# A change to a kernel

A Trainium2 kernel in raw Bass. Each change is traced through the code before it is run; then its result is given, and at the end why.

## The inputs

From the reference program:

~~~python
D_MODEL = 1024
BATCH = 1
SEQ = 1024
DEPTH = 2
Q_BLOCK = 128
NEG_INF = -1e30
MLA_HEADS = 8
MLA_Q_LORA = 256
MLA_KV_LORA = 128
MLA_NOPE_DIM = 64
MLA_ROPE_DIM = 32
MLA_V_DIM = 64
MLA_QK_DIM = MLA_NOPE_DIM + MLA_ROPE_DIM
ROPE_THETA = 10000.0
CONV_CHANNELS = 512
CONV_WIDTH = 31
MIX0_IN = MLA_Q_LORA + MLA_KV_LORA + MLA_ROPE_DIM + 2 * CONV_CHANNELS
MIX0_OUT = MLA_HEADS * MLA_V_DIM + CONV_CHANNELS
NSA_HEADS = 16
NSA_KV_GROUPS = 2
NSA_HEADS_PER_GROUP = NSA_HEADS // NSA_KV_GROUPS
NSA_HEAD_DIM = 64
NSA_KV_WIDTH = NSA_KV_GROUPS * NSA_HEAD_DIM
NSA_IN = NSA_HEADS * NSA_HEAD_DIM + 6 * NSA_KV_WIDTH + 3 * NSA_HEADS
CMP_BLOCK = 32
CMP_STRIDE = 16
CMP_HIDDEN = 128
SLC_BLOCK = 64
SLC_TOP_N = 8
WINDOW = 256
FORCE_SCORE = 1e4
MOE_GROUPS = 4
MOE_EXPERTS_PER_GROUP = 8
MOE_EXPERTS = MOE_GROUPS * MOE_EXPERTS_PER_GROUP
MOE_TOP_K = 2
MOE_HIDDEN = 256
MOE_ROW_BLOCK = 128
kernel_name = "hybrid_mla_conformer_nsa_hmoe"
~~~

The reference program's inputs, by name, type and shape:

~~~text
x: float32 [1, 1024, 1024]
positions: int32 [1, 1024]
norm_mix: float32 [2, 1024]
norm_ffn: float32 [2, 1024]
mix0_w_in: float32 [1, 1024, 1440]
mla_q_a_norm: float32 [1, 256]
mla_w_uq: float32 [1, 256, 768]
mla_kv_a_norm: float32 [1, 128]
mla_w_ukv: float32 [1, 128, 1024]
mla_q_norm: float32 [1, 96]
mla_k_norm: float32 [1, 96]
conv_dw_w: float32 [1, 31, 512]
conv_dw_b: float32 [1, 512]
conv_ln_g: float32 [1, 512]
conv_ln_b: float32 [1, 512]
mix0_w_out: float32 [1, 1024, 1024]
nsa_w_in: float32 [1, 1024, 1840]
nsa_q_norm: float32 [1, 64]
nsa_k_norm_cmp: float32 [1, 64]
nsa_k_norm_slc: float32 [1, 64]
nsa_k_norm_win: float32 [1, 64]
nsa_cmp_pe_k: float32 [1, 32, 64]
nsa_cmp_w1_k: float32 [1, 2048, 128]
nsa_cmp_w2_k: float32 [1, 128, 64]
nsa_cmp_pe_v: float32 [1, 32, 64]
nsa_cmp_w1_v: float32 [1, 2048, 128]
nsa_cmp_w2_v: float32 [1, 128, 64]
nsa_w_out: float32 [1, 1024, 1024]
moe_router_group: float32 [2, 1024, 4]
moe_router_group_b: float32 [2, 4]
moe_router_expert: float32 [2, 1024, 32]
moe_router_expert_b: float32 [2, 32]
moe_w_gate: float32 [2, 32, 1024, 256]
moe_w_up: float32 [2, 32, 1024, 256]
moe_w_down: float32 [2, 32, 256, 1024]
~~~

## The kernel

This version passes the check below. Parts that the changes do not touch are left out, as marked.

~~~python
from contextlib import ExitStack
import numpy as np
import concourse.bass as bass
from concourse import mybir
F32 = mybir.dt.float32
I32 = mybir.dt.int32
U32 = mybir.dt.uint32
ALU = mybir.AluOpType
ACT = mybir.ActivationFunctionType
X_AXIS = mybir.AxisListType.X
P = 128
SEQ = 1024
TILES = SEQ // P
TILE_ORDER = (0, 7, 1, 6, 2, 5, 3, 4)
D = 1024
CHUNKS = D // P
BANK = 512
# ... lines 18 to 21 left out
Q_LORA = 256
KV_LORA = 128
NOPE = 64
ROPE = 32
HALF = ROPE // 2
V_DIM = 64
QK = NOPE + ROPE
LATENT = Q_LORA + KV_LORA + ROPE
CONV = 512
CONV_TILES = CONV // P
TAPS = 31
MIX0_IN = LATENT + 2 * CONV
ROPE_THETA = 10000.0
class Phase:
# ... lines 36 to 45 left out
    def ps(self, name, shape=(P, BANK)):
        return self.stack.enter_context(self.nc.psum_tensor(f"{self.name}_{name}", list(shape), F32))
    def sem(self, name):
        s = self.stack.enter_context(self.nc.semaphore(f"{self.name}_{name}"))
        Phase.numbers.append(s.num)
        return s
def clear_semaphores(nc):
    numbers = sorted(set(Phase.numbers))
    ends = [n for n in numbers if n + 1 not in numbers]
    for first, last in zip([n for n in numbers if n - 1 not in numbers], ends):
        nc.gpsimd.sem_clear(range(first, last + 1))
# ... lines 57 to 60 left out
        self.eng, self.sem, self.n = eng, sem, 0
# ... lines 62 to 64 left out
        self.eng.wait_ge(self.sem, self.n)
def over(ap, shape):
    return ap.broadcast_to(list(shape))
SMALL_ROWS = TILES + 3 * (CONV // P) + LATENT // P
# ... lines 69 to 78 stand in the diff
    row = TILES
    for name in ("conv_dw_b", "conv_ln_g", "conv_ln_b", "mla_q_a_norm", "mla_kv_a_norm"):
# ... lines 81 to 90 stand in the diff
        mean = ph.sb("mean", [P, TILES])
        rstd = ph.sb("rstd", [P, TILES])
        turn = [ph.ps(f"turn{i}") for i in range(6)]
        small_ps = ph.ps("small")
        (zeroed, ident_ready, squared, own, mean_ready, rstd_ready, rows_ready, turned, copied_act, copied_dve, cast,
         small_turned) = (ph.sem(n) for n in (
             "zeroed", "ident", "squared", "own", "mean", "rstd", "rows", "turned", "copied_act", "copied_dve", "cast",
             "small_turned"))
        WIDE = CONV_TILES * TAPS
        def bank(t, half):
            return turn[(2 * t + half) % 6][:, :]
        with nc.Block() as block:
# ... lines 103 to 110 left out
            def _(pe):
                def turn_rows(t):
                    pe.wait_ge(rows_ready, t + 1)
                    if t >= 3:
                        pe.wait_ge(copied_act, t - 2)
                        pe.wait_ge(copied_dve, t - 2)
# ... lines 117 to 120 left out
                def turn_small():
                    pe.wait_ge(small_here, 16 * SMALL_LOADS)
                    pe.wait_ge(cast, 1)
                    for ct in range(CONV_TILES):
# ... lines 125 to 135 stand in the diff
                    act.wait_ge(x_here[t], 16)
                    if t >= 2:
                        act.wait_ge(squared, t - 1)
                    act.activation(square[:, t % 2, :], x_rows[:, t, :], ACT.Square, accum_out=total[:, t:t + 1]).then_inc(squared, 1)
# ... lines 140 to 142 left out
                def copy_half(t):
                    act.wait_ge(turned, t + 1)
                    act.activation(h_cols[:, 0:4, t * P:(t + 1) * P], bank(t, 0).rearrange("p (c n) -> p c n", c=4),
                                   ACT.Copy).then_inc(copied_act, 1)
# ... lines 147 to 156 left out
            def _(dve):
# ... lines 158 to 162 left out
                def scale(t):
                    dve.wait_ge(x_here[t], 16)
                    dve.wait_ge(rstd_ready, t + 1)
                    if t == 0:
                        dve.wait_ge(gain_here, 16)
# ... lines 168 to 171 left out
                def copy_half(t):
                    dve.wait_ge(turned, t + 1)
                    dve.tensor_copy(h_cols[:, 4:8, t * P:(t + 1) * P],
                                    bank(t, 1).rearrange("p (c n) -> p c n", c=4)).then_inc(copied_dve, 1)
                def copy_small():
                    dve.wait_ge(small_turned, 1)
                    dve.tensor_copy(taps[:, :, :].rearrange("p c j -> p (c j)"), small_ps[:, 0:WIDE])
                    dve.tensor_copy(small_cols[:, :], small_ps[:, WIDE:WIDE + SMALL_ROWS])
                statistic(0)
                for t in range(TILES):
# ... lines 182 to 186 left out
                    if t == TILES - 4:
                        dve.wait_ge(small_here, 16 * SMALL_LOADS)
# ... lines 189 to 191 left out
PAD = TAPS - 1
PE_TAPS = 12
DVE_TAPS = TAPS - PE_TAPS
FIRST_TILES = CONV_TILES - 1
def conv_tap(dve, j, ct, gated, taps, bias, conv, tapped, done):
    to = conv[:, CONV_TILES, :] if j % 2 else conv[:, ct, :]
    shifted, w = gated[ct][:, j:j + SEQ], taps[:, ct, j:j + 1]
    if done >= 2:
        dve.wait_ge(tapped, done - 1)
    if j == 0:
        ins = dve.tensor_scalar(to, shifted, w, bias[:, ct:ct + 1], ALU.mult, ALU.add)
# ... lines 203 to 206 left out
    ins.then_inc(tapped, 1)
def conv_sum(dve, ct, conv, tapped, done):
    dve.wait_ge(tapped, done)
# ... lines 210 to 223 stand in the diff
            ph.sem(n) for n in ("padded", "projected", "sig", "glu", "tapped", "freq", "angles", "ang_own"))
        lat_done, lat_copied, lat_summed = ph.sem("lat_done"), ph.sem("lat_copied"), ph.sem("lat_summed")
        with nc.Block() as block:
# ... lines 227 to 231 left out
            def _(pe):
                def unit(u):
                    ct, half = u // HALVES, u % HALVES
# ... lines 235 to 241 stand in the diff
                    last.then_inc(projected, 1)
                def latent(t):
                    if t >= 2:
                        pe.wait_ge(lat_copied, t - 1)
                    for c in range(CHUNKS):
# ... lines 247 to 254 stand in the diff
                unit(6)
                unit(7)
                for t in range(4, TILES):
                    latent(t)
            @block.scalar
            def _(act):
                def sigmoid(u):
# ... lines 262 to 264 left out
                    act.activation(sig[:, u % 2, :], gate[u % 3][:, :], ACT.Sigmoid).then_inc(sig_ready, 1)
                def latent(t):
                    act.wait_ge(lat_done, t + 1)
                    for part, (lo, hi) in enumerate(((0, Q_LORA), (Q_LORA, Q_LORA + KV_LORA))):
                        if t:
                            act.wait_ge(lat_summed, 2 * t + part - 1)
                        act.activation(junk[:, lo:hi], lat[t % 2][:, lo:hi], ACT.Square,
                                       accum_out=lat_sum[:, part, t:t + 1]).then_inc(lat_summed, 1)
                    act.activation(latents[:, t, :], lat[t % 2][:, 0:LATENT], ACT.Copy).then_inc(lat_copied, 1)
                for j in range(PE_TAPS):
                    at = DVE_TAPS + j
                    act.activation(diag[:, j, :], ident[:, :], ACT.Copy, scale=taps[:, CONV_TILES - 1, at:at + 1])
                act.wait_ge(angles, 2)
                act.activation(sin[:, :, :], ang, ACT.Sin)
                act.activation(cos[:, :, :], shifted, ACT.Sin)
# ... lines 280 to 288 left out
            def _(dve):
# ... lines 290 to 309 left out
                def glu(u):
                    ct, half = u // HALVES, u % HALVES
                    dve.wait_ge(sig_ready, u + 1)
                    dve.tensor_tensor(gated[ct][:, PAD + half * BANK:PAD + (half + 1) * BANK],
                                      val[u % 3][:, :], sig[:, u % 2, :], ALU.mult).then_inc(glu_ready, 1)
                for ct in range(CONV_TILES):
                    dve.memset(gated[ct][:, 0:PAD], 0.0).then_inc(padded, 1)
# ... lines 317 to 321 left out
                for ct in range(FIRST_TILES):
                    dve.wait_ge(glu_ready, HALVES * (ct + 1))
# ... lines 324 to 330 left out
def project_out(nc, name, layer, o_cols, w_view, x_rows, early_w, early_here, ident, logits, h_dram, x_kept, A, held, mask_room=None,
                h_room=None):
    HALVES = D // BANK
# ... lines 334 to 339 left out
    with Phase(nc, name) as ph:
# ... lines 341 to 343 left out
        gain_cols = ph.sb("gain_cols", [P, CHUNKS])
# ... lines 345 to 355 left out
        w_here = (early_here, ph.sem("w_here"))
        (gain_here, route_here, weighted, done, added, squared, own, mean_ready, rstd_ready, rows_ready, turned, copied_act,
         copied_dve, logits_done, logits_ready) = (ph.sem(n) for n in (
# ... lines 359 to 362 left out
        with nc.Block() as block:
            @block.sync
            def _(sp):
                sp.dma_start(gain_cols[:, :], A["norm_ffn"][layer].rearrange("(p c) -> p c", c=CHUNKS)).then_inc(route_here, 16)
                load_router(nc, layer, route_w, route_bias, route_here, A)
                sp.dma_start(late_w[:, :, :], w_view[:, :, BANK:]).then_inc(w_here[1], 16)
                sp.dma_start(gain[:, :], A["norm_ffn"][layer].partition_broadcast(P)).then_inc(gain_here, 16)
# ... lines 370 to 395 left out
            def _(pe):
                def project(t, h):
                    n = PLACE[t, h]
                    if t == 0:
                        pe.wait_ge(w_here[h], 16)
# ... lines 401 to 406 left out
                def turn_x(t):
                    pe.wait_ge(added, PLACE[t, 1] + 1)
                    if t:
                        pe.wait_ge(copied_act, t)
                        pe.wait_ge(copied_dve, t)
# ... lines 412 to 415 left out
                def weigh(t):
                    pe.wait_ge(copied_act, t + 1)
                    pe.wait_ge(copied_dve, t + 1)
# ... lines 419 to 438 left out
            def _(act):
                def copy_half(t):
# ... lines 441 to 443 left out
                    act.activation(x_cols[:, t % 2, 0:4, :].rearrange("p c n -> p (c n)"), turn[0][:, :],
                                   ACT.Copy).then_inc(copied_act, 1)
# ... lines 446 to 462 left out
            def _(dve):
# ... lines 464 to 468 left out
                def copy_half(t):
# ... lines 470 to 472 left out
                    dve.tensor_copy(x_cols[:, t % 2, 4:8, :].rearrange("p c n -> p (c n)"), turn[1][:, :]).then_inc(copied_dve, 1)
# ... lines 474 to 478 left out
                def scale(t):
                    dve.wait_ge(rstd_ready, t + 1)
                    if t == 0:
                        dve.wait_ge(gain_here, 16)
# ... lines 483 to 516 left out
def mla_inputs(nc, latents, lat_sum, q_cols, k_cols, v_rows, conv, gated, taps, conv_bias, conv_out_cols, ln_g, ln_b,
               w_uq, w_ukv, lat_gain, qk_gain, gain_cols, here, sin, cos, causal, ident, ones):
    HEADS2 = 2 * MLA_HEADS
    UP = MLA_HEADS * QK
    HALVES = SEQ // BANK
# ... lines 522 to 525 left out
    FOLDS = HALVES
    diag = tap_diagonals(conv_out_cols)
    with Phase(nc, "mlain") as ph:
        lat_rstd = ph.sb("lat_rstd", [P, 2, TILES])
        lat_cols = ph.sb("lat_cols", [P, 2, 3, P])
        qk = ph.sb("qk", [P, 2, HEADS2, QK])
        sq = ph.sb("sq", [P, 2, HEADS2, QK])
# ... lines 533 to 537 left out
        q_up = ph.ps("q_up", (P, 2 * BANK))
        kv_up = ph.ps("kv_up", (P, 2 * BANK))
        lat_turn = ph.ps("lat_turn")
        conv_ps = ph.ps("conv_ps")
        turn = [ph.ps(f"turn{i}") for i in range(2)]
        (folded, own, lat_rstd_ready, lat_ready, lat_turned, lat_copied, up_done, qk_copied, rope_copied, squared, reduced,
         mean_ready, rstd_ready, scaled, qk_ready, turned, out_act, causal_set, tapped, sum_ready, centred, conv_squared,
         conv_own, conv_mean, conv_rooted, conv_scaled, affine, conv_sig) = (ph.sem(n) for n in (
# ... lines 546 to 552 stand in the diff
            return slice(h * BANK, (h + 1) * BANK)
# ... lines 554 to 559 stand in the diff
                pool.tensor_scalar(w_ukv[:, :], w_ukv[:, :], lat_gain[:, 2:3], 1.0, ALU.mult, ALU.mult).then_inc(folded, 1)
                for n, (angle, half) in enumerate(((cos, 0), (sin, 1), (sin, 0), (cos, 1))):
                    lo = NOPE + half * HALF
# ... lines 563 to 569 stand in the diff
                    pool.tensor_copy(qk[:, t % 2, MLA_HEADS:, NOPE:],
                                     over(latents[:, t:t + 1, Q_LORA + KV_LORA:], (P, MLA_HEADS, ROPE))
                                     ).then_inc(rope_copied, 1)
                    if t == 1:
# ... lines 574 to 578 left out
            def _(pe):
                def turn_latent(t):
# ... lines 581 to 583 left out
                    for c in range(3):
                        last = pe.transpose(lat_turn[:, c * P:(c + 1) * P], latents[:, t, c * P:(c + 1) * P], ident[:, :])
                    last.then_inc(lat_turned, 1)
                def up(t):
# ... lines 588 to 590 left out
                    for lo, hi in ((0, BANK), (BANK, UP)):
                        for c in range(2):
                            last = pe.matmul(q_up[:, lo:hi], lat_cols[:, t % 2, c, :], w_uq[:, c, lo:hi], start=(c == 0), stop=(c == 1))
# ... lines 594 to 600 left out
                def columns(t):
                    pe.wait_ge(qk_ready, t + 1)
                    for g in range(GROUPS):
# ... lines 604 to 606 left out
                        for j in range(4):
                            last = pe.transpose(turn[n % 2][0:QK, j * P:(j + 1) * P], qk[:, t % 2, 4 * g + j, :], ident[:, :])
# ... lines 609 to 613 left out
                def conv_taps(h, lo, hi):
                    for j in range(lo, hi):
                        at = DVE_TAPS + j + h * BANK
                        last = pe.matmul(conv_ps[:, :], diag[:, j, :], gated[LAST][:, at:at + BANK],
                                         start=(j == 0), stop=(j == PE_TAPS - 1))
                    if hi == PE_TAPS:
# ... lines 620 to 626 stand in the diff
                    up(t)
                    if t + 1 < TILES:
                        turn_latent(t + 1)
                    if t == 1:
# ... lines 631 to 633 left out
                    if t == 5:
                        pe.wait_ge(centred, CONV_TILES)
                        conv_sums(conv, 1)
# ... lines 637 to 641 left out
                    if t == 4:
                        pe.wait_ge(tapped, DVE_TAPS + FOLDS + 1)
                        conv_sums(conv, 0)
# ... lines 645 to 649 left out
            def head_columns(n):
# ... lines 651 to 653 left out
                return to[0:QK, h:h + 4, t * P:(t + 1) * P]
            @block.scalar
            def _(act):
                def scale_latent(t):
                    for p, (lo, hi) in enumerate(((0, Q_LORA), (Q_LORA, Q_LORA + KV_LORA))):
                        act.activation(latents[:, t, lo:hi], latents[:, t, lo:hi], ACT.Copy,
# ... lines 660 to 666 left out
                def take(t):
# ... lines 668 to 670 left out
                    act.activation(qk[:, t % 2, 0:MLA_HEADS, :], q_up[:, 0:UP].rearrange("p (h d) -> p h d", d=QK),
                                   ACT.Copy).then_inc(qk_copied, 1)
                    kv = kv_up[:, :].rearrange("p (h d) -> p h d", d=NOPE + V_DIM)
                    act.wait_ge(up_done, 2 * t + 2)
                    act.activation(qk[:, t % 2, MLA_HEADS:, 0:NOPE], kv[:, :, 0:NOPE], ACT.Copy).then_inc(qk_copied, 1)
                    act.activation(v_rows[:, t, :].rearrange("p (h d) -> p h d", d=V_DIM), kv[:, :, NOPE:],
                                   ACT.Copy).then_inc(qk_copied, 1)
                    act.wait_ge(qk_copied, 3 * t + 2)
                    act.wait_ge(rope_copied, t + 1)
                    if t >= 2:
                        act.wait_ge(qk_ready, t - 1)
                    act.activation(sq[:, t % 2], qk[:, t % 2], ACT.Square).then_inc(squared, 1)
# ... lines 683 to 689 stand in the diff
                        act.wait_ge(turned, n + 1)
                        act.activation(head_columns(n), turn[n % 2][0:QK, :].rearrange("p (h n) -> p h n", h=4),
                                       ACT.Copy, scale=gain_cols[0:QK, side:side + 1]).then_inc(out_act, 1)
                def root(t):
# ... lines 694 to 697 left out
                def conv_square(h):
                    for ct in range(CONV_TILES):
                        act.wait_ge(centred, CONV_TILES * h + ct + 1)
                        act.activation(square[:, ct, part(h)], conv[:, ct, part(h)], ACT.Square).then_inc(conv_squared, 1)
# ... lines 702 to 704 left out
                def conv_swish():
                    act.wait_ge(sum_ready, 2 * HALVES)
                    for n in range(HALVES * CONV_TILES):
                        h, ct = n // CONV_TILES, n % CONV_TILES
                        act.wait_ge(conv_scaled, n + 1)
                        act.activation(conv[:, ct, part(h)], conv[:, ct, part(h)], ACT.Identity,
                                       bias=ln_b[:, ct:ct + 1], scale=ln_g[:, ct:ct + 1]).then_inc(affine, 1)
                        act.wait_ge(affine, n + 1)
                        act.activation(square[:, ct, part(h)], conv[:, ct, part(h)], ACT.Sigmoid).then_inc(conv_sig, 1)
                act.wait_ge(own, 3)
                act.activation(lat_rstd[:, :, :], lat_sum[:, :, :], ACT.Sqrt).then_inc(lat_rstd_ready, 1)
# ... lines 716 to 738 left out
            def _(dve):
                def reduce(t):
# ... lines 741 to 746 left out
                    dve.tensor_scalar(ssum[:, b, :], ssum[:, b, :], 1.0 / QK, RMS_EPS, ALU.mult, ALU.add).then_inc(reduced, 1)
                    dve.wait_ge(reduced, 2 * t + 2)
                    dve.reciprocal(ssum[:, b, :], ssum[:, b, :]).then_inc(mean_ready, 1)
                def rotate(t):
                    b = t % 2
                    steps = 7 * t
                    dve.wait_ge(rstd_ready, t + 1)
                    rows = qk[:, b]
# ... lines 755 to 761 stand in the diff
                    for n, x in enumerate((x1, x2, x1, x2)):
                        dve.tensor_tensor(rot[:, n].rearrange("p (s h) d -> p s h d", s=2),
                                          x.rearrange("p (s h) d -> p s h d", s=2),
                                          over(turns[:, n, :, t, :].unsqueeze(2), (P, 2, MLA_HEADS, HALF)),
# ... lines 766 to 771 left out
                def tap(j):
                    folds = 1 if j >= TAPS_FIRST else 0
                    conv_tap(dve, j, LAST, gated, taps, conv_bias, conv, tapped, j + folds)
                def fold(h, done):
                    to = conv[:, CONV_TILES, part(h)]
                    dve.wait_ge(pe_tapped, h + 1)
# ... lines 778 to 780 left out
                def centre(h):
                    dve.wait_ge(sum_ready, h + 1)
                    for ct in range(CONV_TILES):
                        dve.scalar_tensor_tensor(out=conv[:, ct, part(h)], in0=conv_ps[:, :], scalar=-1.0 / CONV,
                                                 in1=conv[:, ct, part(h)], op0=ALU.mult, op1=ALU.add).then_inc(centred, 1)
                def conv_variance(h):
                    dve.wait_ge(sum_ready, HALVES + h + 1)
                    dve.tensor_scalar(conv_inv[:, part(h)], conv_ps[:, :], 1.0 / CONV, LN_EPS, ALU.mult, ALU.add).then_inc(conv_own, 1)
                    dve.wait_ge(conv_own, h + 1)
                    dve.reciprocal(conv_inv[:, part(h)], conv_inv[:, part(h)]).then_inc(conv_mean, 1)
                def conv_scale(h):
# ... lines 792 to 798 stand in the diff
                dve.reciprocal(lat_sum[:, :, :], lat_sum[:, :, :]).then_inc(own, 1)
                j = 0
                for j in range(TAPS_FIRST):
                    tap(j)
                fold(0, TAPS_FIRST)
                j = TAPS_FIRST
                dve.wait_ge(here, HERE)
                for t in range(TILES):
# ... lines 807 to 818 left out
                    if t == 3:
                        fold(1, DVE_TAPS + 1)
                        conv_sum(dve, LAST, conv, tapped, DVE_TAPS + FOLDS)
# ... lines 822 to 827 left out
                for n in range(HALVES * CONV_TILES):
# ... lines 829 to 831 left out
def attend(nc, name, steps, ident, loads=None, prepare=None, room=None):
    S = len(steps)
    BR = len(steps[0]["branches"])
    SUB = 2 * BR
    LAST = BR - 1
    AHEAD = 3 if BR == 1 else 4
    BUFS = AHEAD + 1
    TURNS = 3
    AT = (0, SEQ)
    WIDE = SEQ + (BR - 1) * WIN_BLOCKS * P
# ... lines 842 to 844 left out
    first = np.cumsum([0] + [len(g) for g in groups]).tolist()
# ... lines 846 to 853 left out
    with Phase(nc, name) as ph:
# ... lines 855 to 859 left out
        bias = ph.sb("bias", [P, BUFS, SUB])
# ... lines 861 to 865 left out
        (scored, masked, bias_ready, exp_done, inv_ready, scaled, turned, copied_act, copied_dve, valued, added) = (
            ph.sem(n) for n in ("scored", "masked", "bias", "exp", "inv", "scaled", "turned", "copied_act",
# ... lines 868 to 873 left out
        def copy_group(eng, op, n, sem):
            s, r, lo, hi = flat[n]
# ... lines 876 to 880 left out
        with nc.Block() as block:
# ... lines 882 to 886 left out
            def _(pe):
                def wait_copied(n):
                    if by_act[n]:
                        pe.wait_ge(copied_act, act_count[n])
                    else:
                        pe.wait_ge(copied_dve, dve_count[n])
                def score(s, r):
# ... lines 894 to 899 left out
                    for lo in range(0, w, BANK):
                        hi = min(lo + BANK, w)
# ... lines 902 to 904 left out
                def turn(n):
                    s, r, lo, hi = flat[n]
# ... lines 907 to 914 left out
                def value(n):
                    s, r, lo, hi = flat[n]
# ... lines 917 to 989 left out
            def _(pool):
                for s in range(S):
                    for i in range(SUB):
# ... lines 993 to 995 left out
                        gate = steps[s]["branches"][r]["gate"]
                        pool.tensor_scalar(part(s, r, h), part(s, r, h), inv[:, s % BUFS, i:i + 1],
                                           1.0 if gate is None else gate[h], ALU.mult, ALU.mult).then_inc(scaled, 1)
            @block.vector
            def _(dve):
                def mask(s, i):
# ... lines 1002 to 1006 left out
                    if s >= BUFS and i == 0:
                        dve.wait_ge(turned, first[s - BUFS + 1])
                    dve.tensor_tensor_reduce(part(s, r, h), scores_of(s, r, h), br["mask"], 1.0, -3e38, ALU.add, ALU.max,
                                             top[:, s % BUFS, i:i + 1]).then_inc(masked, 1)
                def biased(s, r):
                    dve.wait_ge(masked, SUB * s + 2 * (r + 1))
                    b, at = s % BUFS, slice(2 * r, 2 * r + 2)
                    if steps[s]["minus"] is None:
                        dve.tensor_scalar(bias[:, b, at], top[:, b, at], -steps[s]["scale"][0], None, ALU.mult).then_inc(bias_ready, 1)
                    else:
                        dve.tensor_tensor(bias[:, b, at], top[:, b, at], steps[s]["minus"], ALU.mult).then_inc(bias_ready, 1)
# ... lines 1018 to 1021 left out
                def add(s):
                    dve.wait_ge(valued, first[s + 1])
# ... lines 1024 to 1100 left out
PER_GROUP = 8
EXPERTS = GROUPS * PER_GROUP
TOP_K = 2
HIDDEN = 256
LOGITS = GROUPS + EXPERTS
FIXED = GROUPS
WIDE = 18
# ... lines 1108 to 1113 left out
WEIGHT_BUFS = 6
# ... lines 1115 to 1128 left out
def places_of(unit):
    if unit < WIDE:
        return [unit]
    first = WIDE + 2 * (unit - WIDE)
# ... lines 1133 to 1144 left out
def pool_semaphores(nc, layer):
    counts = {"x": ROW_BUFS, "y": 1}
    return {k: [nc.alloc_semaphore(f"pool{layer}_{k}{i}") for i in range(n)] for k, n in counts.items()}
GATE, UP, DOWN = range(3)
class Held:
    def __init__(self, nc, layer, ahead):
        self.stored = [nc.alloc_semaphore(f"held{layer}_stored{i}") for i in range(3)]
        self.x_stored, self.masks_stored = (nc.alloc_semaphore(f"held{layer}_{n}") for n in ("x_stored", "masks_stored"))
        self.w_here = [nc.alloc_semaphore(f"held{layer}_here{i}") for i in range(WEIGHT_BUFS)]
# ... lines 1154 to 1164 left out
def load_expert(eng, A, layer, e, w, here, down_free=None):
    gate, up, down = (A[n][layer] for n in ("moe_w_gate", "moe_w_up", "moe_w_down"))
# ... lines 1167 to 1171 left out
def load_place(eng, A, layer, i, order, w, w_here, down_free=None):
# ... lines 1173 to 1184 left out
def route_and_experts(nc, name, layer, logits, w, w_here, ident, ones, index, order, order_ready, more, gates, extra_end, turn_no,
# ... lines 1186 to 1192 left out
    with Phase(nc, name) as ph:
# ... lines 1194 to 1197 left out
        HALF_TILES = T // 2
# ... lines 1199 to 1260 left out
        sig = ph.sb("sig", [P, 2, HIDDEN])
# ... lines 1262 to 1299 left out
        with nc.Block() as block:
# ... lines 1301 to 1316 left out
            def _(pool):
# ... lines 1318 to 1340 left out
                for g in range(GROUPS):
                    first = g * PER_GROUP
# ... lines 1343 to 1749 left out
def take_unit(dve, source, pe_pair, cmp_pair, kind, half, copied):
    for g in range(KV_GROUPS):
        rows = slice(g * HD, (g + 1) * HD)
        for part in range(2):
            skip = CMP_HALF if part and not half else 0
            n = (BANK - skip) // CMP_HALF
            lo = half * BANK + skip - part * CMP_HALF
# ... lines 1757 to 1759 left out
def second_norm(nc, x_rows, used, y_sent, gain_cols, gain_here, ident, h_cols, w_in, w_cmp_here,
                cmp_pair, pe_rows, pe_pair, pe_here, x_view, loads):
    HALF_TILES = TILES // 2
# ... lines 1763 to 1874 left out
def moe(nc, layer, logits, more, ident, ones, h_dram, x_kept, y, spare_w, arena, held, pool_sems, A, load_next=None):
# ... lines 1876 to 1902 left out
HD = 64
# ... lines 1904 to 1910 left out
CMP_HALF = CMP_BLOCK // 2
# ... lines 1912 to 1915 left out
WIN_BLOCKS = WINDOW // P + 1
# ... lines 1917 to 1951 left out
        both = KV_GROUPS * N_CMP
# ... lines 1953 to 2197 left out
def load_compression(eng, w1, w2, gain, here, A):
    for k, kind in enumerate(("k", "v")):
        w_view = A[f"nsa_cmp_w1_{kind}"][0].rearrange("(l d) n -> d l n", d=HD)
# ... lines 2201 to 2215 left out
class Masks:
    def __init__(self, ph, room, side, dram, A, stored):
        at = 0
        self.all, self.dram, self.A = room, dram, A
        self.near, at = room[:, 0:CAUSAL_WIDTH], CAUSAL_WIDTH
        self.window, at = room[:, at:at + WINDOW_WIDTH].rearrange("p (t n) -> p t n", t=TILES), at + WINDOW_WIDTH
# ... lines 2222 to 2224 left out
        at = SLOPE_WIDTH + SMALL_WIDTH
# ... lines 2226 to 2245 left out
    def distances(self, dve, t):
        at, width = causal_at(t), (t + 1) * P
# ... lines 2248 to 2252 left out
        first = max(t + 1 - WIN_BLOCKS, 0) * P
# ... lines 2254 to 2261 left out
    def hide(self, pool):
# ... lines 2263 to 2277 left out
        for t in range(TILES):
# ... lines 2279 to 2281 left out
            first = max(t + 1 - WIN_BLOCKS, 0) * P
# ... lines 2283 to 2286 left out
CHOSEN_EARLY = {5: (7, 3), 6: (6, 4)}
def leave_out(dve, g, t, near, chosen, left_out):
    at, n = causal_at(t), (t + 1) * P // SLC_BLOCK
# ... lines 2290 to 2293 left out
def compressed(nc, q_cols, k_cmp_pair, v_cmp_pair, near_cmp, seen_cmp, fixed, free, slopes, small_here, near_here, gates, near, chosen,
               left_out, o_all, ident):
    W = N_CMP
    PAD = 68
    SHAPE = (P, TILES, 2, W)
    PER_GROUP_PAIRS = PAIRS // KV_GROUPS
    with Phase(nc, "cmpatt") as ph:
# ... lines 2301 to 2306 left out
        bias = ph.sb("bias", [P, 2, TILES, 2])
# ... lines 2308 to 2315 left out
        (cleared, scored, own, shifted, exped, weighted, p_ready, gated, added, turned, copied, valued, out_ready) = (
            ph.sem(n) for n in ("cleared", "scored", "own", "shifted", "exped", "weighted", "p_ready", "gated",
                                "added", "turned", "copied", "valued", "out_ready"))
# ... lines 2319 to 2321 left out
        with nc.Block() as block:
# ... lines 2323 to 2380 left out
            def _(act):
                def exps(i):
# ... lines 2383 to 2386 left out
                    for t in range(TILES):
                        for h in range(2):
                            act.activation(e[:, i % 2, t, h, 0:W], unread(i)[:, t, h, :], ACT.Exp, scale=SLOPES[2 * i + h],
                                           bias=bias[:, i % 2, t, h:h + 1]).then_inc(exped, 1)
# ... lines 2391 to 2410 left out
            def _(dve):
# ... lines 2412 to 2442 left out
                def choose(g):
                    rest = left_out[:, g]
# ... lines 2445 to 2452 left out
                    for t in range(TILES):
                        dve.match_replace(rest[:, t, :], best[:, t, :], score[:, t, :], -BIG).then_inc(own, 1)
# ... lines 2455 to 2458 left out
                dve.wait_ge(small_here, 32)
# ... lines 2460 to 2475 left out
def nsa_attention(nc, q_cols, k_cols, v_rows, near, chosen, left_out, window, slopes, gates, o_all, ident, loads, room):
    PER_GROUP_PAIRS = PAIRS // KV_GROUPS
    early = [t for ts in CHOSEN_EARLY.values() for t in ts]
# ... lines 2479 to 2491 left out
    for pair in range(PAIRS):
        g = pair * KV_GROUPS // PAIRS
        mine = slice(g * HD, (g + 1) * HD)
        for t in TILE_ORDER:
            start = max(t + 1 - WIN_BLOCKS, 0)
            at = causal_at(t)
            steps.append(dict(
# ... lines 2499 to 2501 left out
                branches=[
                    dict(blocks=t + 1, mask=chosen[g][:, at:at + (t + 1) * P],
                         gate=[gates[:, 2 * pair + h, 1, t:t + 1] for h in range(2)],
                         k=[lambda lo, hi, rows=rows, g=g: k_cols[rows, g, lo:hi] for rows in halves],
                         v=[lambda b, mine=mine: v_rows[:, b, 0, mine]] * 2),
                    dict(blocks=t + 1 - start, mask=window[:, t, 0:(t + 1 - start) * P],
                         gate=[gates[:, 2 * pair + h, 2, t:t + 1] for h in range(2)],
# ... lines 2509 to 2514 left out
def load_nsa_w_in(sp, A, arena, w_in_here):
    w_in = nsa_w_in(arena)
    view = A["nsa_w_in"][0].rearrange("(p c) n -> p c n", c=CHUNKS)
    for (lo, hi), here in zip(((KC, KS), (0, KC), (KS, NSA_IN)), w_in_here):
        sp.dma_start(w_in[:, :, lo:hi], view[:, :, lo:hi]).then_inc(here, 16)
def layer1(nc, A, arena, w_in_here, x_rows, used, y_sent, gates, logits, ident, h_dram, x_before, x_kept, mask_dram, held):
# ... lines 2521 to 2523 left out
    with Phase(nc, "layer1") as ph:
# ... lines 2525 to 2533 left out
        cmp_here, x_back, w_out_here, small_here, near_here, window_here = (
            ph.sem(n) for n in ("cmp_here", "x_back", "w_out_here", "small_here", "near_here", "window_here"))
# ... lines 2536 to 2543 left out
        with Phase(nc, "l1m") as mid:
# ... lines 2545 to 2548 left out
            nc.sync.dma_start(near_cmp_and_seen[:, :], mask_dram[:, small_at:small_at + near_width]).then_inc(small_here, 16)
            nc.sync.dma_start(slopes_first[:, :], mask_dram[:, small_at - SLOPE_WIDTH:small_at]).then_inc(small_here, 16)
            with Phase(nc, "l1b") as first:
                h_cols = first.sb("h_cols", [P, CHUNKS, SEQ])
                w_in = nsa_w_in(arena)
                w_cmp_here, w_q_here, w_kv_here = w_in_here
                gain_here = first.sem("gain_here")
                gain_cols = first.sb("gain_cols", [P, CHUNKS])
# ... lines 2557 to 2560 left out
                head_gain_here = first.sem("head_gain_here")
                pe_rows = k_cols[0:CMP_HALF, 0, 0:4 * P].rearrange("l (k h n) -> l k h n", k=2, h=2)
                pe_here = first.sem("pe_here")
                nc.sync.dma_start(gain_cols[:, :], A["norm_mix"][1].rearrange("(p c) -> p c", c=CHUNKS)).then_inc(gain_here, 16)
# ... lines 2565 to 2603 left out
def layer0(nc, A, x_rows, logits, ident, ones, rows_to_clear, h_dram, x_kept, mask_dram, held):
    q_cols = x_rows
    x_view = A["x"].rearrange("b (t p) d -> p (b t) d", p=P)
    with Phase(nc, "layer0") as ph:
# ... lines 2608 to 2612 left out
        latents = o_cols[:, 0:TILES * LATENT].rearrange("p (t n) -> p t n", t=TILES)
        conv_cols = o_view[:, MLA_HEADS * V_DIM // P:, :]
        h_cols = k_cols
        v_flat = v_rows[:, :, :].rearrange("p t n -> p (t n)")
        with Phase(nc, "l0a") as inner:
            conv = inner.sb("conv", [P, CONV_TILES + 1, SEQ])
            gated_last = inner.sb("gated_last", [P, PAD + SEQ])
            gated = [v_flat[:, ct * (PAD + SEQ):(ct + 1) * (PAD + SEQ)] for ct in range(FIRST_TILES)] + [gated_last]
            w_uq = inner.sb("w_uq", [P, 2, MLA_HEADS * QK])
            w_ukv = inner.sb("w_ukv", [P, MLA_HEADS * (NOPE + V_DIM)])
            qk_gain = inner.sb("qk_gain", [P, 2, QK])
            gain_cols = inner.sb("gain_cols", [P, 2])
            taps = inner.sb("taps", [P, CONV_TILES, TAPS])
            small_cols = inner.sb("small_cols", [P, SMALL_ROWS])
            pos, conv_bias, ln_g, ln_b, lat_gain = (small_cols[:, lo:lo + n] for lo, n in (
                (0, TILES), (TILES, CONV_TILES), (TILES + CONV_TILES, CONV_TILES), (TILES + 2 * CONV_TILES, CONV_TILES),
                (TILES + 3 * CONV_TILES, LATENT // P)))
            taps_rows = causal[0:TAPS, 0:CONV]
            small_rows = causal[0:SMALL_ROWS, CONV:CONV + P]
            pos_rows = causal[0:TILES, CONV + P:CONV + 2 * P].bitcast(I32)
            lat_sum = inner.sb("lat_sum", [P, 2, TILES])
            sin = inner.sb("sin", [P, TILES, HALF])
            cos = inner.sb("cos", [P, TILES, HALF])
            small_here, mla_here = inner.sem("small_here"), inner.sem("mla_here")
# ... lines 2637 to 2643 stand in the diff
                sp.dma_start(qk_gain[:, 0, :], A["mla_q_norm"][0].partition_broadcast(P)).then_inc(mla_here, 16)
                sp.dma_start(qk_gain[:, 1, :], A["mla_k_norm"][0].partition_broadcast(P)).then_inc(mla_here, 16)
                with nc.allow_non_contiguous_dma(reason="small, once"):
                    for side, norm in enumerate(("mla_q_norm", "mla_k_norm")):
                        sp.dma_start(gain_cols[0:NOPE, side:side + 1],
                                     A[norm][0][0:NOPE].rearrange("(d o) -> d o", o=1)).then_inc(mla_here, 16)
# ... lines 2650 to 2657 stand in the diff
        out_w = ph.sb("out_w", [P, CHUNKS, BANK])
        out_w_here, x_back = ph.sem("out_w_here"), ph.sem("x_back")
        w_view = A["mix0_w_out"][0].rearrange("(c p) n -> p c n", p=P)
        nc.sync.dma_start(out_w[:, :, :], w_view[:, :, 0:BANK]).then_inc(out_w_here, 16)
# ... lines 2662 to 2669 left out
        project_out(nc, "out0", 0, o_view, w_view, x_rows, out_w, out_w_here, ident, logits, h_dram, x_kept, A, held,
                    (k_cols[:, :, :].rearrange("p c n -> p (c n)"), v_flat, mask_dram))
def trunk(nc, A, out):
# ... lines 2673 to 2677 left out
    with Phase(nc, "trunk") as ph:
        x_rows = ph.sb("x_rows", [P, TILES, D])
        ident = ph.sb("ident", [P, P])
# ... lines 2681 to 2693 left out
        w_in_here = [nc.alloc_semaphore(f"w_in_here{n}") for n in range(3)]
# ... lines 2695 to 2699 left out
        layer1(nc, A, arena, w_in_here, x_rows, used, pool_sems[0]["y"][0], nsa_gates, logits, ident, h_dram, x_kept[0], x_kept[1], mask_dram, held[1])
# ... lines 2701 to 2722 left out
~~~

## The check

Each version is built for the chip and then run in the instruction-level simulator with its race detector on. The run must end, and the outputs must be finite and agree with the reference within bounds. A version can fail by a data race, a semaphore race, a deadlock, NaN or inf, wrong values, a read of memory that it has not written, or a refusal by the build. The simulator fills memory that was never written with NaN and refuses most reads of bytes that still belong to an earlier tile.

## Change 1, to the kernel above

~~~diff
--- before.py
+++ after.py
@@ -69,10 +69,14 @@
 def load_first(sp, A, x_view, x_rows, x_here, gain, gain_here, taps_rows, small_rows, pos_rows, small_here, w_in, w_here):
     def load_x(t):
         sp.dma_start(x_rows[:, t, :], x_view[:, t, :]).then_inc(x_here[t], 16)
+    w_view = A["mix0_w_in"][0].rearrange("(p c) n -> p c n", c=CHUNKS)
+    w_val_here, w_gate_here, w_rest_here = w_here
+    def load_w(lo, hi, here):
+        sp.dma_start(w_in[:, :, lo:hi], w_view[:, :, lo:hi]).then_inc(here, 16)
     load_x(0)
     load_x(1)
     sp.dma_start(gain[:, :], A["norm_mix"][0].partition_broadcast(P)).then_inc(gain_here, 16)
-    for t in range(2, TILES):
+    for t in range(2, TILES - 2):
         load_x(t)
     sp.dma_start(pos_rows, A["positions"].rearrange("b (t p) -> (b t) p", p=P)).then_inc(small_here, 16)
     sp.dma_start(taps_rows, A["conv_dw_w"][0]).then_inc(small_here, 16)
@@ -81,10 +85,18 @@
         rows = A[name][0].rearrange("(c p) -> c p", p=P)
         sp.dma_start(small_rows[row:row + rows.shape[0], :], rows).then_inc(small_here, 16)
         row += rows.shape[0]
-    sp.dma_start(w_in[:, :, :], A["mix0_w_in"][0].rearrange("(p c) n -> p c n", c=CHUNKS)).then_inc(w_here, 16)
+    load_w(LATENT, LATENT + P, w_val_here)
+    for t in range(TILES - 2, TILES):
+        load_x(t)
+    load_w(LATENT + CONV, LATENT + CONV + P, w_gate_here)
+    load_w(LATENT + P, LATENT + CONV, w_rest_here)
+    load_w(LATENT + CONV + P, MIX0_IN, w_rest_here)
+    load_w(0, LATENT, w_rest_here)
 SMALL_LOADS = 7
+REST_LOADS = 3
+FIRST_CHUNKS = 6
 def first_norm(nc, x_rows, x_here, gain, gain_here, ident, ones, h_cols, scratch, taps_rows, small_rows, pos_rows, small_here,
-               taps, small_cols):
+               taps, small_cols, w_in, w_val_here, first_val):
     with Phase(nc, "norm0") as ph:
         square, h_rows = scratch[:, 0:2, :], scratch[:, 2:5, :]
         total = ph.sb("total", [P, TILES])
@@ -125,11 +137,23 @@
                         pe.transpose(small_ps[:, ct * TAPS:(ct + 1) * TAPS], taps_rows[:, ct * P:(ct + 1) * P], ident[0:TAPS, 0:TAPS])
                     pe.transpose(small_ps[:, WIDE:WIDE + SMALL_ROWS], small_rows, ident[0:SMALL_ROWS, 0:SMALL_ROWS]
                                  ).then_inc(small_turned, 1)
+                def first_unit(lo, hi):
+                    for c in range(lo, hi):
+                        pe.matmul(first_val[:, :], w_in[:, c, LATENT:LATENT + P], h_cols[:, c, 0:BANK],
+                                  start=(c == 0), stop=(c == CHUNKS - 1))
+                HALF_TILES = TILES // 2
                 pe.wait_ge(ident_ready, 1)
                 for t in range(TILES):
                     turn_rows(t)
+                    if t == HALF_TILES - 1:
+                        pe.wait_ge(w_val_here, 16)
+                        pe.wait_ge(copied_act, HALF_TILES)
+                        pe.wait_ge(copied_dve, HALF_TILES)
+                    if HALF_TILES - 1 <= t < TILES - 1:
+                        first_unit(t - HALF_TILES + 1, t - HALF_TILES + 2)
                     if t == TILES - 3:
                         turn_small()
+                first_unit(HALF_TILES, FIRST_CHUNKS)
             @block.scalar
             def _(act):
                 def statistic(t):
@@ -210,14 +234,14 @@
     dve.tensor_tensor(conv[:, ct, :], conv[:, ct, :], conv[:, CONV_TILES, :], ALU.add).then_inc(tapped, 1)
 def tap_diagonals(conv_cols):
     return conv_cols.rearrange("p c n -> p (c n)")[:, 0:PE_TAPS * P].rearrange("p (j n) -> p j n", j=PE_TAPS)
-def mix0_input(nc, h_cols, w_in, w_in_here, latents, lat_sum, conv, gated, taps, bias, pos, sin, cos, scratch, sig, ident, diag):
+def mix0_input(nc, h_cols, w_in, w_here, first_val, latents, lat_sum, conv, gated, taps, bias, pos, sin, cos, scratch, sig, ident, diag):
     HALVES = SEQ // BANK
     WIDTH = TILES * HALF
     with Phase(nc, "mix0in") as ph:
         freq = ph.sb("freq", [P, HALF])
         ang, turns, shifted = (scratch[:, i * WIDTH:(i + 1) * WIDTH].rearrange("p (t h) -> p t h", t=TILES) for i in range(3))
         junk = scratch[:, 3 * WIDTH:3 * WIDTH + Q_LORA + KV_LORA]
-        val = [ph.ps(f"val{i}") for i in range(3)]
+        val = [first_val] + [ph.ps(f"val{i}") for i in range(1, 3)]
         gate = [ph.ps(f"gate{i}") for i in range(3)]
         lat = [ph.ps(f"lat{i}") for i in range(2)]
         padded, projected, sig_ready, glu_ready, tapped, freq_set, angles, ang_own = (
@@ -235,7 +259,9 @@
                     if u >= 3:
                         pe.wait_ge(glu_ready, u - 2)
                     for to, first in ((val[u % 3], LATENT), (gate[u % 3], LATENT + CONV)):
-                        for c in range(CHUNKS):
+                        if u == 0 and first > LATENT:
+                            pe.wait_ge(w_gate_here, 16)
+                        for c in range(FIRST_CHUNKS if u == 0 and first == LATENT else 0, CHUNKS):
                             last = pe.matmul(to[:, :], w_in[:, c, first + ct * P:first + (ct + 1) * P],
                                              h_cols[:, c, half * BANK:(half + 1) * BANK],
                                              start=(c == 0), stop=(c == CHUNKS - 1))
@@ -247,8 +273,10 @@
                         last = pe.matmul(lat[t % 2][:, 0:LATENT], h_cols[:, c, t * P:(t + 1) * P],
                                          w_in[:, c, 0:LATENT], start=(c == 0), stop=(c == CHUNKS - 1))
                     last.then_inc(lat_done, 1)
-                pe.wait_ge(w_in_here, 16)
+                w_gate_here, w_rest_here = w_here
                 for u in range(6):
+                    if u == HALVES:
+                        pe.wait_ge(w_rest_here, 16 * REST_LOADS)
                     unit(u)
                 for t in range(4):
                     latent(t)
@@ -546,7 +574,8 @@
              "folded", "own", "lat_rstd", "lat_ready", "lat_turned", "lat_copied", "up", "qk_copied", "rope", "squared",
              "reduced", "mean", "rstd", "scaled", "qk_ready", "turned", "out_act", "causal_set", "tapped", "sums",
              "centred", "conv_squared", "conv_own", "conv_mean", "conv_rooted", "conv_scaled", "affine", "conv_sig"))
-        pe_tapped, turns_ready, gain_ready = ph.sem("pe_tapped"), ph.sem("turns_ready"), ph.sem("gain_ready")
+        pe_tapped = ph.sem("pe_tapped")
+        FOLDED_UP, FOLDED_TURNS = 4, 4 + 2 * 4
         GROUPS = HEADS2 // 4
         square = conv_out_cols
         def part(h):
@@ -554,6 +583,7 @@
         with nc.Block() as block:
             @block.gpsimd
             def _(pool):
+                pool.memset(gain_cols[NOPE:QK, :], 1.0).then_inc(folded, 1)
                 pool.wait_ge(here, HERE)
                 for c in range(2):
                     pool.tensor_scalar(w_uq[:, c, :], w_uq[:, c, :], lat_gain[:, c:c + 1], 1.0, ALU.mult, ALU.mult).then_inc(folded, 1)
@@ -563,7 +593,7 @@
                     for side in range(2):
                         pool.tensor_tensor(turns[:, n, side, :, :], angle[:, :, :],
                                            over(qk_gain[:, side:side + 1, lo:lo + HALF], (P, TILES, HALF)), ALU.mult
-                                           ).then_inc(turns_ready, 1)
+                                           ).then_inc(folded, 1)
                 for t in range(TILES):
                     if t >= 2:
                         pool.wait_ge(turned, GROUPS * (t - 1))
@@ -620,7 +650,7 @@
                         last.then_inc(pe_tapped, 1)
                 conv_taps(0, 0, PE_TAPS)
                 turn_latent(0)
-                pe.wait_ge(folded, 3)
+                pe.wait_ge(folded, FOLDED_UP)
                 up(0)
                 turn_latent(1)
                 for t in range(1, TILES):
@@ -683,7 +713,7 @@
                 def columns(t):
                     if t == 0:
                         act.wait_ge(here, HERE)
-                        act.wait_ge(gain_ready, 1)
+                        act.wait_ge(folded, FOLDED_UP)
                     for g in range(GROUPS):
                         n = GROUPS * t + g
                         side = g // (GROUPS // 2)
@@ -755,7 +785,7 @@
                     dve.tensor_tensor(rows, rows, over(rstd[:, b, :].unsqueeze(2), (P, HEADS2, QK)), ALU.mult).then_inc(scaled, 1)
                     dve.wait_ge(scaled, steps + 1)
                     if t == 0:
-                        dve.wait_ge(turns_ready, 8)
+                        dve.wait_ge(folded, FOLDED_TURNS)
                     x1, x2 = qk[:, b, :, NOPE:NOPE + HALF], qk[:, b, :, NOPE + HALF:]
                     rot = sq[:, b].rearrange("p h d -> p (h d)")[:, 0:4 * HEADS2 * HALF].rearrange(
                         "p (n h d) -> p n h d", n=4, h=HEADS2)
@@ -792,7 +822,6 @@
                     dve.wait_ge(conv_rooted, h + 1)
                     for ct in range(CONV_TILES):
                         dve.tensor_tensor(conv[:, ct, part(h)], conv[:, ct, part(h)], conv_rstd[:, part(h)], ALU.mult).then_inc(conv_scaled, 1)
-                dve.memset(gain_cols[NOPE:QK, :], 1.0).then_inc(gain_ready, 1)
                 dve.tensor_scalar(lat_sum[:, 0, :], lat_sum[:, 0, :], 1.0 / Q_LORA, RMS_EPS, ALU.mult, ALU.add).then_inc(own, 1)
                 dve.tensor_scalar(lat_sum[:, 1, :], lat_sum[:, 1, :], 1.0 / KV_LORA, RMS_EPS, ALU.mult, ALU.add).then_inc(own, 1)
                 dve.wait_ge(own, 2)
@@ -2637,7 +2666,8 @@
             with Phase(nc, "l0b") as early:
                 w_in = early.sb("w_in", [P, CHUNKS, MIX0_IN])
                 gain = early.sb("gain", [P, D])
-                w_here, gain_here = early.sem("w_here"), early.sem("gain_here")
+                first_val = early.ps("first_val")
+                w_here, gain_here = [early.sem(f"w_here_{n}") for n in ("val", "gate", "rest")], early.sem("gain_here")
                 x_here = [early.sem(f"x_here{t}") for t in range(TILES)]
                 sp = nc.sync
                 load_first(sp, A, x_view, x_rows, x_here, gain, gain_here, taps_rows, small_rows, pos_rows, small_here, w_in, w_here)
@@ -2650,8 +2680,8 @@
                 sp.dma_start(w_uq[:, :, :], A["mla_w_uq"][0].rearrange("(c p) n -> p c n", p=P)).then_inc(mla_here, 16)
                 sp.dma_start(w_ukv[:, :], A["mla_w_ukv"][0]).then_inc(mla_here, 16)
                 first_norm(nc, x_rows, x_here, gain, gain_here, ident, ones, h_cols, conv, taps_rows, small_rows, pos_rows,
-                           small_here, taps, small_cols)
-                mix0_input(nc, h_cols, w_in, w_here, latents, lat_sum, conv, gated, taps, conv_bias, pos,
+                           small_here, taps, small_cols, w_in, w_here[0], first_val)
+                mix0_input(nc, h_cols, w_in, w_here[1:], first_val, latents, lat_sum, conv, gated, taps, conv_bias, pos,
                            sin, cos, causal, gain[:, :].rearrange("p (b n) -> p b n", b=2), ident, tap_diagonals(conv_cols))
             mla_inputs(nc, latents, lat_sum, q_cols, k_cols, v_rows, conv, gated, taps, conv_bias, conv_cols, ln_g, ln_b,
                        w_uq, w_ukv, lat_gain, qk_gain, gain_cols, mla_here, sin, cos, causal, ident, ones)
~~~

### Trace

1. The diff, hunk by hunk.
- `load_first`, first hunk: adds `load_w`; `w_here` becomes three semaphores; the x loop stops at tile 5.
- `load_first`, second hunk: the `w_in` DMA becomes five column slices with x tiles 6 and 7 between them; `REST_LOADS = 3`, `FIRST_CHUNKS = 6`.
- `first_norm` PE: `first_unit` runs chunks 0 to 5 of unit 0's value matmul into PSUM `first_val`, among the transposes.
- `mix0_input`: `val[0]` is `first_val`.
- `unit`: u = 0 resumes at chunk 6 and waits on `w_gate_here` before the gate.
- `mix0_input` PE: `w_in_here` wait removed; `w_rest_here >= 48` at u = 2.
- `mla_inputs`: `turns_ready` and `gain_ready` removed; `FOLDED_UP = 4`, `FOLDED_TURNS = 12`.
- Pool: `memset` of `gain_cols[64:96]` first, incrementing `folded`.
- Pool: the `turns` products increment `folded`.
- PE waits `folded >= 4`.
- ACT `columns` waits `folded >= 4`.
- DVE `rotate` waits `folded >= 12`.
- DVE's `memset` of `gain_cols` removed.
- `layer0`: `first_val` allocated in phase `l0b`; three semaphores; new arguments.

2. Do the five slices cover `w_in`? LATENT = 256 + 128 + 32 = 416, MIX0_IN = 1440. Slices: val [416, 544), gate [928, 1056), rest [544, 928), [1056, 1440), [0, 416). The union is [0, 1440) with no overlap. `w_val_here` and `w_gate_here` each have one DMA (final 16); `w_rest_here` has three (final 48). The Trainium skill, "DMA: Bandwidth & Descriptors", warns that a partial count on a shared semaphore proves nothing; every wait here names the final count, 16, 16 and 48. x tiles 0, 1, 2..5, 6..7 are each loaded once on `x_here[t]`. The small loads are 2 + 5 = 7 = `SMALL_LOADS`, unchanged.

3. Does PSUM still fit? In `norm0`: six `turn` banks, `small_ps`, and `first_val` held by `l0b`: 6 + 1 + 1 = 8 banks. In `mix0in`: `first_val`, `val1`, `val2`, three `gate`, two `lat`: 1 + 2 + 3 + 2 = 8. The old `mix0in` alone took 3 + 3 + 2 = 8, so no outer phase holds a bank. `l0b` closes before `mla_inputs`, whose 2 + 2 + 1 + 1 + 2 = 8 is untouched. Both phases land exactly on 8.

4. `first_unit` by hand, HALF_TILES = 4. t = 3: after `turn_rows(3)`, waits `w_val_here >= 16`, `copied_act >= 4`, `copied_dve >= 4`, then `first_unit(0, 1)`. t = 4: `first_unit(1, 2)`. t = 5: `(2, 3)`, then `turn_small`. t = 6: `(3, 4)`. t = 7: condition `t < 7` false. After the loop `first_unit(4, 6)`. Chunks 0..5 once each; `unit(0)` adds 6 and 7 with `stop` at 7. The moving operand `h_cols[:, c, 0:512]` is tiles 0..3; ACT's `copy_half` writes chunks 0:4 and DVE's chunks 4:8, one increment per tile, so count 4 on each covers all four tiles. Later copies write columns 512 and up, disjoint from the read. Shapes: stationary 128 × 128, output 512 fp32, one bank.

5. Is the open accumulation group disturbed? `start` is set at c = 0 only. The interleaved transposes target `turn[...]` and `small_ps`, other tensors of a full bank each. The Trainium skill, "PSUM — Partial Sum Buffer", states that a first matmul clears bits only in its own bank and that only TensorE changes them. In `mix0in` nothing writes `first_val` before chunk 6, so chunks 6 and 7 add onto set bits. No other engine touches the bank until `glu(0)`, which waits `sig_ready >= 1`. The reuse at u = 3 keeps `pe.wait_ge(glu_ready, u - 2)` and starts again at c = 0. The last matmuls of `norm0` carry no increment, but their only successor on that bank is a PE matmul, and matmuls complete in program order.

6. Can the new PE waits at t = 3 block for ever? PE now needs `copied_act >= 4` and `copied_dve >= 4` before `turn_rows(4)`; before, it needed count 2 there. `copy_half(3)` needs `turned >= 4`, given by `turn_rows(3)`. A cycle needs an ACT or DVE wait, placed ahead of `copy_half(3)`, on something PE does later: `turned >= 5` or `small_turned`. Copies go in tile order, so `turned >= 5` follows `copy_half(3)`. `turn_small` runs at t = 5 after `turn_rows(5)`, and needs `cast`, produced by DVE at `t == TILES - 4`. The place of `copy_small` and the loop order on ACT and DVE lie in lines left out. ACT's `statistic` look-ahead waits only on `x_here` and on ACT's own earlier `squared` increments, and every DMA is issued by SP with no wait. The printed lines form no cycle.

7. `mix0_input` weights. u = 0, ct = 0: value columns [416, 544), already waited on by PE in `norm0`; gate columns [928, 1056) after `w_gate_here >= 16` (`first` = 928 > 416). u = 1: ct = 0, half 1, the same columns. u = 2: ct = 1, columns [544, 672) and [1056, 1184), after `w_rest_here >= 48`. u = 7: ct = 3, [800, 928) and [1312, 1440). `latent(t)` reads [0, 416) after u = 5, behind the same wait. `w_gate_here` is bound in the enclosing function before `unit(0)` is called, so the closure resolves. `last` at u = 0 is the gate's chunk 7.

8. `folded` counts on Pool: memset 1, two `w_uq` products 2 and 3, `w_ukv` 4, then 4 × 2 `turns` products 5..12. The old wait of 3 matches the three weight products. PE's 4 is meant as the fourth instruction, DVE's 12 as the twelfth. Can 4 be met by a different set? All increments come from one engine. The Trainium skill, "GPSIMD Engine Reference", states that each core starts the next instruction after finishing its own share and that completion needs all eight cores; instruction N + 1 therefore cannot complete before every core has finished N, and the count follows program order. 12 is the final count among the printed lines; lines 574 to 578, under `if t == 1`, are left out.

9. The moved memset. GpSimd writes SBUF partitions 64..95, a start on a quadrant boundary, fp32: legal. It runs before `pool.wait_ge(here, HERE)`, while the DMAs into `gain_cols[0:NOPE]` may be in flight; those cover partitions 0..63, disjoint. No other Pool instruction reads these bytes, so the warning about cores reading each other's output does not apply. ACT reads `gain_cols[0:QK]` after `here >= HERE` and `folded >= 4`, which includes increment 1. The removed DVE memset carried only `gain_ready`, whose one waiter was replaced; DVE's `own` counts 2 and 3 are unchanged.

10. Weighing. Coverage, banks, DMA counts and `folded` counts all agree. The remaining doubts are possible rather than shown: the tighter wait at t = 3 against unprinted loop orders, and the intermediate wait on `folded`. The riskiest new access is the accumulation into `first_val` across two blocks, reading `h_cols[:, c, 0:BANK]`; it is closed by `pe.wait_ge(copied_act, HALF_TILES)`, `pe.wait_ge(copied_dve, HALF_TILES)` and the single `start=(c == 0)`. The version is expected to pass.

Verdict before the run: it passes the check (chance of passing: 77 in 100).

### Result

The version failed with a data race.

~~~text
RaceCondition: Serialization hazard (Pool instruction with Q7 core 0 writing SBUF partitions 64-79 then Pool instruction with Q7 core 4 writing SBUF partitions 64-79): the earlier instruction is Pool instruction #25 and engine Pool is only synchronized with Pool instructions through #24 when the current instruction issues; two Q7 cores both reading, or both writing, the same 16 SBUF partitions at the same time can corrupt data and hang the Pool engine (seen on trn2 hardware). Make the Pool engine wait for the earlier instruction's completion before it issues the current one.
Earlier instruction:
I-907 :  PL Memset out=[dt.float32@l0a_gain_cols_set+128:[[2, 32], [1, 2]]] mode=Const constant=1065353216  update:S[mlain_folded]++1
Current instruction:
I-909 :  PL TensorScalarPtr wait:S[l0a_mla_here]>=96 out=[dt.float32@l0a_w_uq_set:[[1536, 128], [1, 768]]] in=[dt.float32@l0a_w_uq_set:[[1536, 128], [1, 768]], dt.float32@l0a_small_cols_set+20:[[23, 128], [1, 1]], 1] op0=AluOpType.mult reverse0=False op1=AluOpType.mult reverse1=False apply_transpose=False is_tensor_scalar_addr=False is_scalar_tensor_tensor=False is_tensor_tensor_scan=False negate_second_output=False  update:S[mlain_folded]++1
~~~

## Trying a fix

The earlier instruction, I-907 (Pool #25), is the moved `memset` of `gain_cols[NOPE:QK, :]`: 32 partitions from 64. Pool cores are counted from an operand's start partition, so core 0 writes 64-79 there. The current one, I-909, is the first `w_uq` product, over 128 partitions from 0, in which core 4 writes 64-79. Between them stands only `pool.wait_ge(here, HERE)`, the message's `l0a_mla_here` >= 96, which counts DMAs; Pool is synchronized through #24 alone. The added `pool.memset` line set it off; step 9 looked only for reads of the same bytes. The repair here makes Pool wait for the memset's completion, its own `folded` increment, before the first product. A wait directly behind the memset covers all later Pool work and keeps the move. The other Pool writes printed in this block start at partition 0.

~~~diff
--- before.py
+++ after.py
@@ -585,4 +585,5 @@
             def _(pool):
                 pool.memset(gain_cols[NOPE:QK, :], 1.0).then_inc(folded, 1)
+                pool.wait_ge(folded, 1)
                 pool.wait_ge(here, HERE)
                 for c in range(2):
~~~

At the new wait `folded` can hold only the memset's increment, so count 1 means all its cores have finished before any product issues. The wait depends on nothing later, so it cannot deadlock, and the totals 4 and 12 stay as they are. What remains is a fault hidden behind this one: the intermediate wait `FOLDED_UP` on a semaphore that goes on rising, or the early matmuls into `first_val`. Both look ordered by their engines' queues, so a pass is likely. Chance of passing: 88 in 100.

The patched version passed the check.

The run confirms that one wait on Pool clears the hazard and that no other fault shows behind it in the simulator; the patched version was not run on a chip. The patch cures the fault. It gives up only the overlap of the memset with the first `w_uq` product and keeps the whole change. The wait could equally stand after `pool.wait_ge(here, HERE)`, still ahead of the first product.

## Why change 1 failed

The rule comes from the message: two Q7 cores must not both write, or both read, the same 16 partitions at once, even in different tensors. Before the change the memset ran on DVE, so the first `w_uq` product had no such neighbour on Pool. On trn2 the overlap has been seen to corrupt data and hang the engine; whether the cores meet depends on timing, and this version was not run on a chip.

The trace in hindsight. Step 9 stopped short: "No other Pool instruction reads these bytes, so the warning about cores reading each other's output does not apply." That sentence holds, but it tests for shared bytes only. It never asked which cores run the memset on 64..95, and it never paired the memset with its Pool neighbour. The exact rule is in the message, but the missing completion wait was visible in the printed hunk.

Step 10 then wrongly named the `first_val` accumulation as the riskiest access and expected a pass; the moved memset was the access that failed. The trace named no second fault. Its two doubts, the wait at t = 3 and the intermediate `folded` count, stand unchanged in the patched version, which passed. The `folded` count is safe because increments 5 to 12 are ordered after the four that the wait counts, as step 8 argued.

To carry over. Two GpSimd compute instructions whose operands start at different partitions can reach the same 16 partitions through different Q7 cores. Where both read or both write those partitions, even in different tensors, or the later one reads bytes that the earlier one wrote there, check that GpSimd waits for the earlier one's completion before it issues the later one. A wait between them on the semaphore of a DMA that does not itself follow the earlier instruction's completion does not order them.
